# A change to a kernel

A Trainium2 kernel in raw Bass. Each change is traced through the code before it is run; then its result is given, and at the end why.

## The inputs

From the reference program:

~~~python
D_MODEL = 1024
BATCH = 1
SEQ = 128
DEPTH = 1
DEC_BATCH = 1
DEC_SEQ = 512
PAST_LEN = 128
GRID_W = 64
N_HEADS = 8
N_KV_HEADS = 2
GROUP = N_HEADS // N_KV_HEADS
HEAD_DIM = 64
ATTN_WIDTH = N_HEADS * HEAD_DIM
KV_WIDTH = N_KV_HEADS * HEAD_DIM
WINDOW = 128
BLOCK = 128
ROPE_THETA = 10000.0
AXIS_DIM = HEAD_DIM // 2
AXIS_FREQS = AXIS_DIM // 2
CONV_CH = D_MODEL - ATTN_WIDTH
CONV_K = 31
CONV_PAD = CONV_K // 2
IN_WIDTH = ATTN_WIDTH + 2 * KV_WIDTH + 2 * CONV_CH
MIX_WIDTH = ATTN_WIDTH + CONV_CH
N_KEYS = 128
N_EXPERTS = N_KEYS * N_KEYS
PEER_HEADS = 8
PEER_QDIM = 256
PEER_HALF = PEER_QDIM // 2
PEER_TOPK = 16
PEER_TOKEN_BLOCK = 128
EPS = 1e-6
kernel_name = "hybrid_dit_swa_conformer_peer_step"
_drawn_inputs = setup_inputs
def setup_inputs(seed: int = 0) -> dict:
    key = jax.random.key(seed)
    ks = jax.random.split(key, 24)
    f = jnp.float32
    n = lambda k, shape, s: jax.random.normal(k, shape, f) * s
    return {
        "x_prompt": n(ks[0], (BATCH, SEQ, D_MODEL), 1.0),
        "x_sample": n(ks[1], (DEC_BATCH, DEC_SEQ, D_MODEL), 1.0),
        "cache_k": n(ks[2], (DEC_BATCH, DEPTH, PAST_LEN, N_KV_HEADS, HEAD_DIM), 1.0),
        "cache_v": n(ks[3], (DEC_BATCH, DEPTH, PAST_LEN, N_KV_HEADS, HEAD_DIM), 1.0),
        "c": n(ks[4], (DEC_BATCH, D_MODEL), 1.0),
        "c_ctx": n(ks[5], (D_MODEL,), 1.0),
        "norm1": 1.0 + n(ks[6], (DEPTH, D_MODEL), 0.01),
        "norm2": 1.0 + n(ks[7], (DEPTH, D_MODEL), 0.01),
        "w_ada": n(ks[8], (DEPTH, D_MODEL, 6 * D_MODEL), 0.5 * D_MODEL ** -0.5),
        "b_ada": n(ks[9], (DEPTH, 6 * D_MODEL), 0.02),
        "w_in": n(ks[10], (DEPTH, D_MODEL, IN_WIDTH), D_MODEL ** -0.5),
        "w_out": n(ks[11], (DEPTH, MIX_WIDTH, D_MODEL), MIX_WIDTH ** -0.5),
        "q_norm": 1.0 + n(ks[12], (DEPTH, HEAD_DIM), 0.01),
        "k_norm": 1.0 + n(ks[13], (DEPTH, HEAD_DIM), 0.01),
        "attn_sink": n(ks[14], (DEPTH, N_HEADS), 0.5),
        "conv_dw": n(ks[15], (DEPTH, CONV_K, CONV_CH), CONV_K ** -0.5),
        "conv_dw_b": n(ks[16], (DEPTH, CONV_CH), 0.02),
        "conv_ln_g": 1.0 + n(ks[17], (DEPTH, CONV_CH), 0.01),
        "conv_ln_b": n(ks[18], (DEPTH, CONV_CH), 0.02),
        "conv_pw": n(ks[19], (DEPTH, CONV_CH, CONV_CH), CONV_CH ** -0.5),
        "peer_wq": n(ks[20], (DEPTH, D_MODEL, PEER_HEADS * PEER_QDIM), D_MODEL ** -0.5),
        "peer_keys": n(ks[21], (DEPTH, PEER_HEADS, 2, N_KEYS, PEER_HALF), PEER_HALF ** -0.5),
        "peer_u": n(ks[22], (DEPTH, N_EXPERTS, D_MODEL), D_MODEL ** -0.5),
        "peer_v": n(ks[23], (DEPTH, N_EXPERTS, D_MODEL), 1.0),
    }
def setup_inputs(seed=0):
    import zlib
    import numpy as np
    out = dict(_drawn_inputs(seed))
    spreads = {}
    factors = {'cache_k': 3.197,
     'cache_v': 11.356,
     'norm1': 5.718,
     'norm2': 11.131,
     'q_norm': 8.0,
     'k_norm': 5.518,
     'attn_sink': 8.0,
     'conv_dw_b': 4.348,
     'conv_ln_g': 36.58,
     'conv_ln_b': 17.754}
    for name, (base, spread) in spreads.items():
        noise = np.random.default_rng([zlib.crc32(name.encode()), seed]).standard_normal(out[name].shape)
        drawn = base * np.exp(spread * noise) if base else spread * noise
        out[name] = __import__('jax').numpy.asarray(drawn.astype(out[name].dtype))
    for name, factor in factors.items():
        out[name] = (out[name] * factor).astype(out[name].dtype)
    return out
~~~

## The kernel

This version passes the check below. Parts that the changes do not touch are left out, as marked.

~~~python
from contextlib import ExitStack
import concourse.bass as bass
from concourse import mybir
F32 = mybir.dt.float32
F32R = mybir.dt.float32r
BF16 = mybir.dt.bfloat16
U32 = mybir.dt.uint32
ACT = mybir.ActivationFunctionType
ALU = mybir.AluOpType
AX_X = mybir.AxisListType.X
P = 128
D = 1024
DC = D // P
T_L, T_P = 512, 128
N = T_L + T_P
# ... lines 16 to 21 left out
HEADS, KV, HD = 8, 2, 64
QC = HEADS * HD // P
QK = QC + 1
CC = 4
TAPS, PAD = 31, 15
NY = T_L + PAD + T_P
YP = T_L + PAD
# ... lines 29 to 38 left out
EARLY = TOP // 2
# ... lines 40 to 49 left out
RING = 4
N_ADA1, N_IN, N_ADA2, N_PW, N_OUT, N_WQ, N_ADA3 = 16, 14, 24, 4, 8, 16, 8
S_PW, S_OUT, S_WQ, S_ADA3, S_END = 54, 58, 66, 82, 90
ADA_G = 4
N_MID = N_ADA2 // ADA_G
ADA_H = ADA_G // 2
N_HALF = N_ADA2 // ADA_H
GROUPS1 = N_ADA1 // ADA_G
ADA_SEQ = (0, 4, 8, 14)
IN_SEQ = (12, 13)
TURN_BANK = (7, 6, 7, 4)
N_LEAD = 18
IN_KINDS = [("a", 0), ("g", 0), ("a", 1), ("g", 1), ("k", 0), ("a", 2), ("g", 2), ("q", 1), ("q", 2), ("a", 3), ("g", 3), ("q", 3), ("q", 4), ("v", 0)]
PARTNER_RUNS = P // (HD // 4)
# ... lines 64 to 70 stand in the diff
def in_block(b):
    return IN_SEQ[b] if b < 2 else N_LEAD + b - 2 + ADA_H * sum(len(MID_HALVES.get(a, ())) for a in range(b))
def in_done(b):
    return N_LEAD - 1 + b if b < 2 else in_block(b) + 1
def mid_bank(b):
    return 7 if b == N_IN - 1 else 6
def half_block(b, j):
# ... lines 78 to 84 stand in the diff
GSTEPS = SLOTS // 16
NUMBER_STEPS = 2 + len(ID_RUNS)
HEAD_STEPS = 2 * 5 * TILES + len(RUNS) + 5 * TILES + 2
TOP_STEPS = 2 * 5 * TILES + len(RUNS) + 4 * TILES
N_SUMMED = TILES - N_GATHER
GR = 4
GB = 16
JB = 8
# ... lines 93 to 99 left out
def attention_units():
    units = []
    for t, pair in ((TP, 0), (0, 0), (TP, 1), (0, 1), *((t, pair) for t in range(1, T_L // P) for pair in range(QC // 2))):
# ... lines 103 to 106 left out
        elif t == T_L // P - 1:
# ... lines 108 to 116 left out
def build(nc, x_in, wblk, vecs, consts, kctx, vctx, keys, table, ublk, vtab, y_out, o_k, o_v):
    ctx = ExitStack()
    with ctx:
        def sb(name, shape, dt=F32):
            return ctx.enter_context(nc.sbuf_tensor(name, shape, dt))
        def sem(name):
            return ctx.enter_context(nc.semaphore(name))
        x = sb("x", [P, DC, N])
        vec = sb("vec", [P, V_END])
        con = sb("con", [P, C_END])
# ... lines 127 to 140 left out
        rr = sb("rr", [P, QK, KV * TILES])
# ... lines 142 to 162 left out
        z = view(11264, QK, N)
        GLW = PAD + T_L + PAD + T_P + PAD
# ... lines 165 to 173 left out
        kc = view(35072, P)
        vc = view(35200, P)
# ... lines 176 to 178 left out
        rope = view(29296, 2, 2, 512)
# ... lines 180 to 213 left out
        vlo0 = split("vlo0", 35584, [P, D])
        hhi, hlo = split("hhi", 27648, [P, DC, ND]), split("hlo", 30720, [P, DC, ND])
        g_dram = nc.dram_tensor("g_dram", [KEYS // QUAD, P, NG, QUAD * TG], F32).ap()
        psum = ctx.enter_context(nc.psum_tensor("psum", [P, 8, 512], F32))
        def bank(b, n=1):
            return psum[:, b:b + n, :].rearrange("p a n -> p (a n)")
        ld_vec = sem("ld_vec"); ld_x = sem("ld_x"); ld_con = sem("ld_con"); ld_sel = sem("ld_sel"); ld_key = sem("ld_key"); cond_zero = sem("cond_zero"); ones_set = sem("ones_set"); cond_set = sem("cond_set")
# ... lines 221 to 227 stand in the diff
        slot_summed = sem("slot_summed"); less_set = sem("less_set"); exped = sem("exped"); picked = sem("picked"); found = sem("found"); looked = sem("looked")
        ranked = sem("ranked"); folded = sem("folded"); number_step = sem("number_step"); valued = sem("valued"); valued_early = sem("valued_early"); folded_early = sem("folded_early"); h2_tp = sem("h2_tp"); xg_ready = sem("xg_ready"); shift_laid = sem("shift_laid"); q_scaled = sem("q_scaled"); q_shift = sem("q_shift"); mix_hi = sem("mix_hi"); mix_lo = sem("mix_lo"); out_hi = sem("out_hi"); out_lo = sem("out_lo")
        h2_tok = sem("h2_tok"); dve_step = sem("dve_step"); topk_step = sem("topk_step"); paced = sem("paced")
        paced_pool = sem("paced_pool"); by_slot = sem("by_slot"); slot_number = sem("slot_number"); slot_set = sem("slot_set"); tried = sem("tried"); dense_looked = sem("dense_looked"); halves_set = sem("halves_set"); row_numbers_set = sem("row_numbers_set")
        hot_a_set = sem("hot_a_set"); hot_b_set = sem("hot_b_set"); hot_c_set = sem("hot_c_set"); away_set = sem("away_set")
        g_made = sem("g_made"); v_first = sem("v_first"); w_first = sem("w_first"); whi_first = sem("whi_first"); wlo_first = sem("wlo_first"); quad_in = [sem("quad_in0"), sem("quad_in1")]; g_laid = sem("g_laid"); hsplit = sem("hsplit"); uhi_set = sem("uhi_set"); ulo_set = sem("ulo_set")
        vhi_set = sem("vhi_set"); vlo_set = sem("vlo_set"); act_done = sem("act_done"); gel_set = sem("gel_set"); w_set = sem("w_set")
        whi_set = sem("whi_set"); wlo_set = sem("wlo_set"); out_done = sem("out_done"); row_used = sem("row_used")
        ix_copied = sem("ix_copied"); dots = sem("dots"); gelued = sem("gelued"); coef = sem("coef");
        summed = sem("summed"); evacuated = sem("evacuated"); fin_tp = sem("fin_tp"); fin_read = sem("fin_read"); fin_scaled = sem("fin_scaled"); fin_added = sem("fin_added"); stored = sem("stored")
        kv_stored = sem("kv_stored")
        lead_in = [sem(f"lead_in{i}") for i in range(N_LEAD)]
        ring_in = [sem(f"ring_in{i}") for i in range(RING)]
        u_in, v_in, g_in, g_out = ([sem(f"{n}{i}") for i in range(2)] for n in ("u_in", "v_in", "g_in", "g_out"))
        row_in = [sem(f"row_in{i}") for i in range(GR)]
# ... lines 243 to 245 left out
        ident = con[:, C_ID:C_ID + P]
# ... lines 247 to 266 left out
        def _(sp):
            def load(blk, n):
                def one(j, i=None):
                    at = blk + j
                    src = wblk[at] if i is None else wblk[bass.ds(i * RING + at, 1)].rearrange("a p c n -> (a p) c n")
                    sp.wait_ge(blk_done, at - RING + 1 if i is None else i * RING + (at - RING + 1))
                    sp.dma_start(ring[:, at % RING], src).then_inc(ring_in[at % RING], 16)
                whole = n // RING
                with sp.Fori(0, whole) as i:
                    for j in range(RING):
                        one(j, i)
                for j in range(whole * RING, n):
                    one(j)
# ... lines 280 to 292 stand in the diff
            load(S_OUT, S_END - S_OUT)
            vv = vtab.rearrange("(i j two) n -> j i (two n)", i=KEYS, two=2)
            def u_pair(b, r):
                sp.dma_start(uraw[:, b].rearrange("p two c n -> p (two c n)"), ublk[r].rearrange("a p n -> (a p) n")).then_inc(u_in[b], 16)
            def v_pair(b, r):
                sp.dma_start(vraw[:, b].rearrange("p two n -> p (two n)"), vv[r].rearrange("a i n -> (a i) n")).then_inc(v_in[b], 16)
            def weights_quad(b, r, kept):
                sp.dma_start(gin[:, b, 1:, :].rearrange("p g m -> p (g m)"), g_dram[r, :, 1:, :].rearrange("a i g m -> (a i) (g m)")).then_inc(g_in[b], 16)
# ... lines 301 to 365 left out
        def _(pe):
            def weights(seq, i=None):
# ... lines 368 to 371 left out
                pe.wait_ge(ring_in[seq % RING], n if i is None else i * 16 + n)
                return ring[:, seq % RING]
            def ada(seq, b, j0=0, j1=ADA_G):
                for j in range(j0, j1):
                    w = weights(seq + j - j0)
                    for c in range(DC):
                        at = COLS * (c % 4)
                        last = pe.matmul(psum[at:at + COLS, b, j * P:(j + 1) * P], scond[:, c, :], w[:, c, :], start=(c < 4), stop=(c >= DC - 4))
                    last.then_inc(blk_done, 1)
            def ada_turn(rows_, b, g):
                for j in range(ADA_G):
                    col = 2 * (ADA_G * g + j)
                    last = pe.matmul(psum[:, b, col:col + 2], rows_[:, j * P:(j + 1) * P], con[:, C_SEL:C_SEL + 2], start=True, stop=True)
                return last
            def mid_turn(rows_, b):
                for j in range(ADA_G):
                    last = pe.transpose(psum[:, b, j * P:(j + 1) * P], rows_[:, j * P:(j + 1) * P], ident)
                return last
            def both(dst, w, src, l0, p0, start, stop):
                pe.matmul(dst[:, 0:512], w, src[:, l0:l0 + T_L], start=start, stop=stop)
                return pe.matmul(dst[:, 512:N], w, src[:, p0:p0 + T_P], start=start, stop=stop)
            def column_sum(src, chunks, k):
                if k:
                    pe.wait_ge(sums_read, k)
                for c in range(chunks):
                    last = both(stat, ones[:], src[:, c, :], 0, T_L, c == 0, c == chunks - 1)
                last.then_inc(sums, 1)
            def linear(dst, w, src, chunks=DC, p0=T_L, fresh=None, gated=False):
                for c in range(chunks):
                    if fresh is not None:
# ... lines 402 to 404 left out
                    last = both(dst, w[:, c, :], src[:, c, :], 0, p0, c == 0, c == chunks - 1)
# ... lines 406 to 408 left out
            pe.wait_ge(ld_sel, 16)
# ... lines 410 to 412 left out
            def first_chunk(c):
                pe.wait_ge(h_ready, c + 1)
                for b in range(2):
                    w = weights(IN_SEQ[b])
                    last = both(lin[b], w[:, c, :], h[:, c, :], 0, T_L, c == 0, c == DC - 1)
# ... lines 418 to 421 left out
            for k in range(4):
                if k == 2:
                    pe.wait_ge(squares, 2)
                last = both(stat, ones[:], h[:, 4 * (k // 2) + k % 2, :], 0, T_L, k == 0, k == 3)
# ... lines 426 to 432 left out
            pe.wait_ge(mod_set, 1)
# ... lines 434 to 436 left out
            pe.wait_ge(mod_set, 2)
# ... lines 438 to 442 left out
            def root_sums(c):
                pe.wait_ge(lin_act, QK_BLOCK[c] + 1)
                if c:
                    pe.wait_ge(znorm, c)
# ... lines 447 to 449 left out
                for t in range(TILES):
                    at = 2 * P + KV * (TILES * c + t)
                    last = pe.matmul(psum[:, 5, at:at + KV], zsq[:, c % 2, t * P:(t + 1) * P], con[:, C_SUM:C_SUM + KV], start=True, stop=True)
                last.then_inc(root_summed, 1)
            def spread_root(c):
                pe.wait_ge(rooted, c + 1)
                if c:
                    pe.wait_ge(znorm, c)
# ... lines 458 to 460 left out
            pe.wait_ge(mod_set, GROUPS1)
            ada(half_block(1, 0), 7, 0, ADA_H)
            for b, (kind, _) in enumerate(IN_KINDS):
# ... lines 464 to 467 left out
                if kind == "v":
                    for t in range(TILES):
# ... lines 470 to 474 left out
                        if t == 0:
                            root_sums(QK - 1)
                        if t == TILES - 2:
                            spread_root(QK - 1)
                else:
                    for c in range(DC):
                        last = both(lin[b % 2], w[:, c, :], h[:, c, :], 0, T_L, c == 0, c == DC - 1)
# ... lines 482 to 485 left out
                        if c == 2 and b == QK_BLOCK[QK - 1]:
                            root_sums(QK - 2)
                        if c == 6 and b == QK_BLOCK[QK - 1]:
                            spread_root(QK - 2)
                if b in MID_TURN:
                    pe.wait_ge(row_copied, GROUPS1 + MID_TURN[b] + 1)
                    pe.wait_ge(mod_set, GROUPS1 + MID_TURN[b])
                    mid_turn(modrow[1][:, MID_TURN[b] % 2], mid_bank(b)).then_inc(ada_tp, 1)
                for j, i in enumerate(MID_HALVES.get(b, ())):
                    ada(half_block(b, j), 7, ADA_H * (i % 2), ADA_H * (i % 2 + 1))
# ... lines 496 to 501 stand in the diff
                    pe.wait_ge(sums_read, 3)
                for cc in range(2):
                    k = 2 * un + cc
                    if k >= 2:
                        pe.wait_ge(sc_read, 2 * k - 2)
                    for at, own, t0, m in spans:
                        for g in range(KV):
                            part = slice(HD * g, HD * g + HD)
                            kt = z[part, 0, t0 * P:(t0 + m) * P] if own else kc[part, :]
                            last = pe.matmul(psum[:, 4 + 2 * cc + g, at * P:(at + m) * P], z[part, 1 + 2 * pair + cc, t * P:(t + 1) * P], kt,
                                             start=True, stop=True)
                    last.then_inc(sc_done, 1)
            def turned(un):
# ... lines 515 to 517 left out
                pe.wait_ge(rd_set, un + 1)
                for cc in range(2):
                    last = pe.transpose(psum[:, 1 + 2 * (un % 2), (2 + cc) * P:(3 + cc) * P], spread_rd[:, un % 2, cc, :], ident)
                last.then_inc(rd_turned, 1)
                pe.wait_ge(ex_done, un + 1)
                for j in range(4):
# ... lines 524 to 526 left out
                    for b in range(nk):
                        last = pe.transpose(psum[:, 2 * (k % 2), b * P:(b + 1) * P], sm[un % 3][:, j, b * P:(b + 1) * P], ident)
                    last.then_inc(tp_done, 1)
            def values(un):
# ... lines 531 to 533 left out
                for at, own, t0, m in spans:
                    for j in range(m):
                        for g in range(KV):
                            v = vtok[:, t0 + j, HD * g:HD * g + HD] if own else vc[:, HD * g:HD * g + HD]
                            last = pe.matmul(psum[HD * g:HD * g + HD, 1 + 2 * (un % 2), 0:2 * P], v,
                                             pt[:, un % 2, at + j, 2 * g:2 * g + 2].rearrange("p h n -> p (h n)"),
                                             start=(kb == 0), stop=(kb == nk - 1))
                        kb += 1
                last.then_inc(pv_done, 1)
            def conv_sum(src, b, chunks):
                for c in range(chunks):
# ... lines 545 to 552 stand in the diff
            pe.wait_ge(conv_step, CC * TAP_OPS)
            conv_sum(y, 2, CC)
            pe.wait_ge(qk_ready, QK)
            for un in range(N_UNITS):
                if un + 2 < N_UNITS:
                    score(un + 2)
                if un == 0:
                    pe.wait_ge(sums_read, 2)
# ... lines 561 to 589 left out
            pe.wait_ge(mod_set, GROUPS1 + N_MID)
            for j in range(N_OUT):
                out_block(j)
            def early_queries(j):
                pe.wait_ge(lin_dve, N_OUT + j)
                w = weights(S_WQ + j)
                for c in range(DC):
                    if j == 0:
                        pe.wait_ge(xg_ready, c + 1)
                    pe.matmul(lin[j][:, 0:T_L], w[:, c, :], xg[:, c, 0:T_L], start=(c == 0), stop=(c == DC - 1))
                    last = pe.matmul(lin[j][:, T_L:N + 2], w[:, c, :], xg[:, c, T_L:N + 2], start=(c == 0), stop=(c == DC - 1))
                    if j == 0 and c == 3:
                        pe.wait_ge(piled, DC - 2)
                        both(stat, ones[:], h[:, 0, :], 0, T_L, True, False)
                        pe.wait_ge(squares, 3 + DC)
                        both(stat, ones[:], h[:, DC - 1, :], 0, T_L, False, True).then_inc(sums, 1)
# ... lines 606 to 609 left out
            def key_scores(b, i=None):
                at = b % RING
                pe.wait_ge(lin_act, N_IN + N_PW + b + 1 if i is None else i * RING + (N_IN + N_PW + b + 1))
                if i is None:
# ... lines 614 to 617 left out
                kt = keyT[:, b, :] if i is None else keyT[:, bass.ds(i * RING + b, 1), :].rearrange("p a n -> p (a n)")
                for k, t in enumerate(ORDER):
                    b0 = 4 + 2 * (b % 2) + k // 4
                    last = pe.matmul(psum[:, b0, (k % 4) * P:(k % 4 + 1) * P], q[:, at, t * P:(t + 1) * P], kt, start=True, stop=True)
# ... lines 622 to 633 left out
            def tile_turn(k):
                t = ORDER[k]
                for half in range(2):
                    for c in range(4):
                        last = pe.transpose(psum[:, 2 + half, c * P:(c + 1) * P], h[:, 4 * half + c, t * P:(t + 1) * P], ident)
# ... lines 639 to 644 left out
            pe.wait_ge(row_copied, GROUPS1 + (N_ADA2 + N_ADA3) // ADA_G)
# ... lines 646 to 649 left out
            for k in range(N_DENSE):
# ... lines 651 to 653 left out
                pe.transpose(psum[:, SLOT_BANK[k], 0:P], ef[:, N_GATHER + k, :], ident)
                pe.transpose(psum[:, SLOT_BANK[k], P:2 * P], gw[:, N_GATHER + k, :], ident).then_inc(by_slot, 1)
            pe.wait_ge(mod_set, GROUPS1 + 1 + N_MID)
            pe.wait_ge(h2_tok, 2 * N_GATHER)
            early = [(n, c, k) for n in range(2) for c in range(DC) for k in range(3)]
            for b in range(ND // 4):
# ... lines 660 to 664 left out
                for m in range(4):
                    last = pe.matmul(psum[:, 4 + b % 4, m * P:(m + 1) * P], hot_a[:, b % 4, m, :], hot_b[:, b % 4, m, :], start=True, stop=True)
# ... lines 667 to 671 left out
                if b >= ND // 8:
                    n, c, k = early[b - ND // 8]
                    w, m = ((uhi[:, n], hhi), (uhi[:, n], hlo), (ulo[:, n], hhi))[k]
                    last = pe.matmul(psum[:, n, 0:ND], w[:, c, :], m[:, c, :], start=(c == 0 and k == 0), stop=(c == DC - 1 and k == 2))
                    if c == DC - 1 and k == 2:
                        last.then_inc(act_done, 1)
            def activations(n, jj):
# ... lines 679 to 683 left out
                for c in range(DC):
                    for w, m in ((uhi[:, b], hhi), (uhi[:, b], hlo), (ulo[:, jj % 4], hhi)):
                        last = pe.matmul(psum[:, b, 0:ND], w[:, c, :], m[:, c, :], start=(m_ == 0), stop=(m_ == 3 * DC - 1))
                        m_ += 1
                last.then_inc(act_done, 1)
            def outputs(n, jj, start, stop):
# ... lines 690 to 692 left out
                for t in range(N_DENSE):
                    part = slice(t * P, (t + 1) * P)
                    for half in range(2):
                        cols = slice(512 * half, 512 * (half + 1))
                        for k, (w, m) in enumerate(((whi[:, b], vhi[:, b]), (whi[:, b], vlo[:, r]), (wlo[:, r], vhi[:, b]))):
                            last = pe.matmul(psum[:, 2 + 2 * t + half, :], w[:, part], m[:, cols], start=start and k == 0, stop=stop and k == 2)
# ... lines 699 to 752 left out
        def _(act):
            def add_shift(half, col, chunks=range(DC)):
                for c in chunks:
                    act.wait_ge(scaled, DC * half + c + 1)
                    act.activation(h[:, c, 0:T_L], h[:, c, 0:T_L], ACT.Identity, bias=mod[:, col + c, 0:1])
                    act.activation(h[:, c, T_L:N], h[:, c, T_L:N], ACT.Identity, bias=mod[:, col + c, 1:2]).then_inc(h_ready, 1)
# ... lines 759 to 766 left out
            def copy_rows(done, dst, b):
                act.wait_ge(blk_done, done)
                act.copy(dst, psum[:, b, :]).then_inc(row_copied, 1)
# ... lines 770 to 778 left out
            def fetch_partners(c):
                act.wait_ge(znorm, c + 1)
                if c >= 2:
                    act.wait_ge(qk_ready, c - 1)
                run = HD // 4
                for r in range(PARTNER_RUNS):
                    act.dma_start(rope[run * r:run * (r + 1), c % 2, 1, :], z[run * (r ^ 1):run * (r ^ 1) + run, c, 0:T_L]).then_inc(partners_in[c % 2], 16)
            for b, (kind, c) in enumerate(IN_KINDS):
                act.wait_ge(blk_done, in_done(b))
                src = lin[b % 2][:, 0:N]
                if kind == "v":
                    act.copy(vtok.rearrange("p t n -> p (t n)"), src).then_inc(lin_act, 1)
                elif kind in "kq":
                    act.copy(z[:, c, :], src)
                    if c >= 2:
                        act.wait_ge(root_summed, c - 1)
                    act.activation(zsq[:, c % 2, :], src, ACT.Square).then_inc(lin_act, 1)
                else:
                    left, right, func = (ga, gap, ACT.Copy) if kind == "a" else (gg, ggp, ACT.Sigmoid)
                    act.activation(left[:, c, :], src[:, 0:T_L], func)
                    act.activation(right[:, c, :], src[:, T_L:N], func).then_inc(lin_act, 1)
                if b in MID_TURN:
                    g = MID_TURN[b]
                    act.wait_ge(ada_tp, GROUPS1 + g + 1)
# ... lines 803 to 808 left out
                    last.then_inc(mod_set, 1)
# ... lines 810 to 812 left out
                for c, at in enumerate((5, 8, 9, 11, 12)):
                    if b == at:
                        act.wait_ge(root_inverse, c + 1)
                        if c >= 2:
                            act.wait_ge(spread, c - 1)
                        act.activation(roots[:, c % 2, :].rearrange("p (t d) -> p t d", d=HD), rr[:, c, :].unsqueeze(2).broadcast_to([P, KV * TILES, HD]), ACT.Sqrt)\
                            .then_inc(rooted, 1)
# ... lines 820 to 827 left out
            def lay(un):
# ... lines 829 to 831 left out
                act.wait_ge(rd_turned, un + 1)
                act.copy(turned_rd[:, un % 2].rearrange("p c n -> p (c n)"), psum[:, 1 + 2 * (un % 2), 2 * P:4 * P]).then_inc(rd_laid, 1)
                if un >= 2:
                    act.wait_ge(pv_done, un - 1)
                for j in range(4):
                    k, at = 4 * un + j, 2 * (j % 2) + j // 2
                    act.wait_ge(tp_done, k + 1)
                    act.copy(pt[:, un % 2, 0:nk, at, :], psum[:, 2 * (k % 2), 0:nk * P].rearrange("p (k n) -> p k n", k=nk)).then_inc(tp_read, 1)
# ... lines 840 to 847 left out
            def gate(c):
                act.wait_ge(yscaled, c + 1)
                act.activation(y[:, c, :], y[:, c, :], ACT.Silu, bias=V(V_LB + c), scale=V(V_LG + c)).then_inc(y_ready, 1)
            for c in range(CC):
                gate(c)
            act.dma_start(o_k, z[:, 0, T_L:N]).then_inc(kv_stored, 16)
# ... lines 854 to 869 left out
            for j in range(N_OUT):
# ... lines 871 to 875 left out
                act.activation(xg[:, j, T_L:N], x[:, j, T_L:N], ACT.Copy, scale=gain[:, 1, 1, j:j + 1]).then_inc(xg_ready, 1)
            act.wait_ge(inverse, 3)
            act.activation(rb[:, 0:N], rb[:, 0:N], ACT.Sqrt).then_inc(root, 1)
            def finish_query(j):
# ... lines 880 to 884 left out
                act.activation(q[:, j, T_L:N], q[:, j, T_L:N], ACT.Identity, bias=qshift[:, j, 1:2]).then_inc(lin_act, 1)
# ... lines 886 to 904 left out
            def sum_slots(head, tiles):
                for k in tiles:
                    t = N_GATHER + k
                    act.wait_ge(valued, head * TILES + k + 1)
                    for pick in range(TOP):
                        at = head * TOP + pick
                        src = hit_early[:, t, :, pick] if pick < EARLY else hit_late[:, t, :, pick - EARLY]
# ... lines 912 to 923 left out
            def token_rows(k):
                for half in range(2):
                    act.wait_ge(h2_tp, 2 * k + half + 1)
                    act.copy(h2tok[:, k, 512 * half:512 * (half + 1)], psum[:, 2 + half, :]).then_inc(h2_tok, 1)
# ... lines 928 to 945 left out
            for k in range(N_DENSE):
                t = ORDER[N_GATHER + k]
                act.wait_ge(by_slot, k + 1)
                act.copy(eT[:, t * P:(t + 1) * P], psum[:, SLOT_BANK[k], 0:P]).then_inc(slot_number, 1)
                act.copy(gT[:, t * P:(t + 1) * P], psum[:, SLOT_BANK[k], P:2 * P])
                act.activation(gnT[:, t * P:(t + 1) * P], psum[:, SLOT_BANK[k], P:2 * P], ACT.Copy, scale=-1.0).then_inc(slot_set, 1)
            def distance(b):
# ... lines 953 to 955 left out
                act.activation(away[:, b % 4, :], con[:, C_IOTA:C_IOTA + KEYS], ACT.Abs, bias=e2T[:, col:col + 1], scale=-1.0).then_inc(away_set, 1)
# ... lines 957 to 969 left out
            def gelu(n, jj):
                act.wait_ge(act_done, n + 1)
                act.activation(wgt[:, jj % 4, :], psum[:, jj % 2, 0:ND], ACT.Gelu).then_inc(gel_set, 1)
# ... lines 973 to 977 left out
            for b in range(ND // 4):
# ... lines 979 to 987 left out
                act.copy(gbuf[:, group % 2, :, 4 * m:4 * m + 4],
                         psum[:, 4 + b % 4, :].rearrange("p (t k) -> p k t", t=4)).then_inc(g_laid, 1)
# ... lines 990 to 1044 left out
            def scale_out(n, turned):
                k = N_GATHER + n
                act.wait_ge(fin_tp, turned)
                for j in range(4):
                    act.activation(scaled_out[:, 4 * n + j, :], psum[:, final_bank(k, 1), j * P:(j + 1) * P], ACT.Copy, scale=final_x(k, 4 + j)[1]).then_inc(fin_scaled, 1)
# ... lines 1050 to 1058 left out
        def _(v):
# ... lines 1060 to 1065 left out
            def read_mod(k, b, n, col):
                v.wait_ge(ada_tp, GROUPS1 - 1 + k)
                bias = V(V_BADA + col, n).unsqueeze(2).broadcast_to([P, n, 2])
                v.tensor_tensor(mod[:, col:col + n, :], psum[:, b, 0:2 * n].rearrange("p (c k) -> p c k", k=2), bias, ALU.add).then_inc(mod_set, 1)
                v.wait_ge(mod_set, GROUPS1 - 1 + k)
            def norm_gain(half, scale_col, norm_col):
                for k in range(2):
                    step(v.scalar_tensor_tensor(out=gain[:, half, k, :], in0=mod[:, scale_col:scale_col + DC, k], scalar=1.0,
                                                in1=V(norm_col, DC), op0=ALU.add, op1=ALU.mult))
                settle()
            def inverse_mean(k, r, src, width):
                v.wait_ge(sums, k)
                v.tensor_scalar(r, src, 1.0 / width, EPS, ALU.mult, ALU.add).then_inc(sums_read, 1)
                v.wait_ge(sums_read, k)
                v.reciprocal(r, r).then_inc(inverse, 1)
            def read_pair(g):
# ... lines 1082 to 1084 left out
                v.tensor_tensor(mod[:, 0:2 * DC, :].rearrange("p (s c) k -> p s c k", s=2)[:, :, pair, :],
                                psum[:, TURN_BANK[g], 2 * ADA_G * g:2 * ADA_G * (g + 1)].rearrange("p (s c k) -> p s c k", s=2, c=2), bias, ALU.add).then_inc(mod_set, 1)
                v.wait_ge(mod_set, g + 1)
                step(v.scalar_tensor_tensor(out=gain[:, 0, :, pair], in0=mod[:, M_SC1 + 2 * g:M_SC1 + 2 * g + 2, :].rearrange("p c k -> p k c"), scalar=1.0,
                                            in1=V(V_NORM1 + 2 * g, 2).unsqueeze(1).broadcast_to([P, 2, 2]), op0=ALU.add, op1=ALU.mult))
                settle()
            def rms_scale(half, root_k, chunks=range(DC)):
                v.wait_ge(root, root_k)
                for c in chunks:
                    v.scalar_tensor_tensor(out=h[:, c, 0:T_L], in0=x[:, c, 0:T_L], scalar=gain[:, half, 0, c:c + 1], in1=rb[:, 0:T_L],
                                           op0=ALU.mult, op1=ALU.mult)
                    v.scalar_tensor_tensor(out=h[:, c, T_L:N], in0=x[:, c, T_L:N], scalar=gain[:, half, 1, c:c + 1], in1=rb[:, T_L:N],
                                           op0=ALU.mult, op1=ALU.mult).then_inc(scaled, 1)
            def taps(c, k0, k1):
                for k in range(k0, k1):
                    src, dst = gl[:, c, k:k + NY], rb if k % 2 else y[:, c, :]
                    w = V(V_CW + TAPS * c + k)
                    if k == 0:
                        ins = v.tensor_scalar(dst, src, w, V(V_CB + c), ALU.mult, ALU.add)
                    elif k == 1:
                        v.wait_ge(conv_step, TAP_OPS * c)
                        ins = v.tensor_scalar(dst, src, w, None, ALU.mult)
                    else:
                        v.wait_ge(conv_step, TAP_OPS * c + k - 1)
                        ins = v.scalar_tensor_tensor(out=dst, in0=src, scalar=w, in1=dst, op0=ALU.mult, op1=ALU.add)
                    ins.then_inc(conv_step, 1)
                if k1 == TAPS:
                    v.wait_ge(conv_step, TAP_OPS * c + TAPS)
                    v.tensor_tensor(y[:, c, :], y[:, c, :], rb, ALU.add).then_inc(conv_step, 1)
            def gate(c, ready):
                v.wait_ge(lin_act, ready)
                step(v.tensor_tensor(gl[:, c, PAD:PAD + T_L], ga[:, c], gg[:, c], ALU.mult))
                step(v.tensor_tensor(gl[:, c, 2 * PAD + T_L:GLW - PAD], gap[:, c], ggp[:, c], ALU.mult))
                settle()
# ... lines 1119 to 1132 left out
            step(v.memset(gl[:, :, PAD + T_L:2 * PAD + T_L], 0.0))
            step(v.memset(gl[:, :, GLW - PAD:], 0.0))
            def inverse_root(c):
                v.wait_ge(root_summed, c + 1)
                at = 2 * P + KV * TILES * c
                step(v.tensor_scalar(rr[:, c, :], psum[:, 5, at:at + KV * TILES], 1.0 / HD, EPS, ALU.mult, ALU.add))
                settle()
                v.reciprocal(rr[:, c, :], rr[:, c, :]).then_inc(root_inverse, 1)
            def unit_root(c):
                v.wait_ge(spread, c + 1)
                v.scalar_tensor_tensor(out=z[:, c, :], in0=z[:, c, :], scalar=V(V_QG if c else V_KG), in1=stat[:, 0:N],
                                       op0=ALU.mult, op1=ALU.mult).then_inc(znorm, 1)
                v.wait_ge(znorm, c + 1)
# ... lines 1146 to 1156 stand in the diff
            gate(1, 4)
            taps(1, 0, 18)
            inverse_root(0)
# ... lines 1160 to 1189 stand in the diff
                if un >= 3:
                    v.wait_ge(tp_done, 4 * (un - 2))
                    v.wait_ge(ex_done, un - 2)
                sink = V(V_SINK + 4 * pair, 4)
                for j in range(4):
                    v.wait_ge(sc_done, 2 * un + j // 2 + 1)
                    v.tensor_tensor_reduce(out=sm[b][:, j, 0:w], in0=psum[:, 4 + j, 0:w], in1=con[:, C_MASK + m0 * P:C_MASK + m0 * P + w], scale=SCALE,
                                           scalar=sink[:, j:j + 1], op0=ALU.add, op1=ALU.max, accum_out=mx[:, b, j:j + 1]).then_inc(sc_read, 1)
                v.wait_ge(sc_read, 4 * un + 4)
                step(v.tensor_scalar(nm[:, b, :], mx[:, b, :], -1.0, None, ALU.mult))
                v.tensor_tensor(sd[:, b, :], sink, mx[:, b, :], ALU.subtract).then_inc(mx_ready, 1)
            def reciprocals(un):
# ... lines 1202 to 1207 left out
                if un >= 2:
                    v.wait_ge(rd_turned, un - 1)
                v.tensor_copy(spread_rd[:, un % 2].rearrange("p c (g d) -> p (c g) d", g=KV), rd[:, b, :].unsqueeze(2).broadcast_to([P, 4, HD])).then_inc(rd_set, 1)
            def mixed(un):
                t, pair, _, _, _ = UNITS[un]
                v.wait_ge(rd_laid, un + 1)
                v.wait_ge(pv_done, un + 1)
                v.tensor_tensor(mix[:, 2 * pair:2 * pair + 2, t * P:(t + 1) * P], psum[:, 1 + 2 * (un % 2), 0:2 * P].rearrange("p (h n) -> p h n", h=2),
                                turned_rd[:, un % 2], ALU.mult).then_inc(attn_ready, 1)
# ... lines 1217 to 1220 left out
            v.tensor_scalar(rb, bank(2, 2)[:, 0:NY], 1.0 / (CC * P), None, ALU.mult).then_inc(sums_read, 1)
            for un in range(N_UNITS):
# ... lines 1223 to 1231 left out
                if un == SQ_UNIT - 3:
                    v.wait_ge(centred, CC)
                    step(v.tensor_tensor(ysq, y, y, ALU.mult))
# ... lines 1235 to 1242 left out
                if un == SQ_UNIT:
                    v.wait_ge(sums, 3)
                    v.tensor_scalar(rb, stat[:, 0:NY], 1.0 / (CC * P), EPS, ALU.mult, ALU.add).then_inc(sums_read, 1)
# ... lines 1246 to 1251 left out
            for c in range(CC):
                v.tensor_tensor(y[:, c, :], y[:, c, :], rb, ALU.mult).then_inc(yscaled, 1)
            mixed(N_UNITS - 1)
            v.wait_ge(mod_set, GROUPS1 + N_MID)
# ... lines 1256 to 1259 left out
            for c in range(DC):
                v.wait_ge(mix_hi, c + 1)
                src = mix[:, c] if c < QC else lin[c % 2][:, 0:N]
                v.tensor_tensor(mlo[:, c], src, mhi[:, c].bitcast(F32), ALU.subtract).then_inc(mix_lo, 1)
                if QC + 1 <= c <= QC + 2:
                    out_rest(c - QC - 1)
            for j in range(N_OUT):
                v.wait_ge(blk_done, S_OUT + j + 1)
                for c0, c1, at, k in ((0, N // 2, 0, 0), (N // 2, T_L, 512, 0), (T_L, N, 512 + T_L - N // 2, 1)):
                    last = v.scalar_tensor_tensor(out=x[:, j, c0:c1], in0=lin[j % 2][:, at:at + c1 - c0], scalar=mod[:, M_G1 + j, k:k + 1], in1=x[:, j, c0:c1],
                                                  op0=ALU.mult, op1=ALU.add)
# ... lines 1271 to 1282 left out
            def scale_query(j):
                v.wait_ge(q_shift, j + 1)
                v.tensor_tensor(q[:, j, :], lin[j][:, 0:N], rb[:, 0:N], ALU.mult).then_inc(q_scaled, 1)
# ... lines 1286 to 1297 left out
            def search(i, first):
# ... lines 1299 to 1305 left out
                def ranked_pair(best8, next8, index8, index_next8, src, rest, read=None):
                    for t in range(TILES):
                        tk(v.max(best8(t), src(t)))
                    own(1)
                    for t in range(TILES):
                        if t == 1:
                            own(1)
                        tk(v.match_replace(rest(t), best8(t), src(t), -3e38))
                    for t in range(TILES):
                        tk(v.max_index(index8(t), best8(t), src(t)))
                    own(TILES)
                    for t in range(TILES):
                        tk(v.max(next8(t), rest(t)))
                        if t == 0 and read is not None:
                            own(1)
                            read()
                    if read is None:
# ... lines 1323 to 1325 left out
                    for t in range(TILES):
                        if t == 1 and read is not None:
                            own(1)
                        tk(v.max_index(index_next8(t), next8(t), rest(t)))
                for s_ in range(2):
                    def sc(t):
                        return psum[:, 4 + 2 * s_ + t // 4, (t % 4) * P:(t % 4 + 1) * P]
# ... lines 1333 to 1370 left out
            v.tensor_copy(count, con[:, C_AT:C_AT + CAND].unsqueeze(2).broadcast_to([P, CAND, EARLY])).then_inc(topk_step, 1)
# ... lines 1372 to 1374 left out
            def tried_numbers(k):
                t = N_GATHER + k
                for hit, place, n in ((hit_early, place_early, N_EARLY), (hit_late, place_late, CAND)):
                    v.tensor_tensor(hit[:, t], place[:, t], eid[:, t, 0:n].unsqueeze(2).broadcast_to([P, n, EARLY]), ALU.mult).then_inc(tried, 1)
# ... lines 1379 to 1464 left out
            def weigh(n, jj):
# ... lines 1466 to 1469 left out
                v.tensor_tensor(wb, wb, gin[:, jj // QUAD, :, m * TG:(m + 1) * TG], ALU.mult).then_inc(w_set, 1)
            def dot(n, jj, k, e):
                sl = 2 * jj + e
                v.wait_ge(row_in[sl % GR], 8 * n - 8 * (jj % (GR // 2)) + 16)
                v.scalar_tensor_tensor(out=rows[:, sl % GR, 0:D], in0=rows[:, sl % GR, 0:D], scalar=1.0, in1=h2tok[:, k, :],
                                       op0=ALU.mult, op1=ALU.mult, accum_out=av[:, sl:sl + 1]).then_inc(dots, 1)
            def add_row(n, jj, k, e, fresh=False):
                sl = 2 * jj + e
                v.wait_ge(coef, 2 * n + (e + 1))
                if fresh:
                    v.tensor_scalar(accs[k][:, e, :], rows[:, sl % GR, D:2 * D], cf[:, sl:sl + 1], None, ALU.mult).then_inc(row_used, 1)
                    return
                v.wait_ge(row_used, 2 * n + e)
                v.scalar_tensor_tensor(out=accs[k][:, e, :], in0=rows[:, sl % GR, D:2 * D], scalar=cf[:, sl:sl + 1], in1=accs[k][:, e, :],
                                       op0=ALU.mult, op1=ALU.add).then_inc(row_used, 1)
            def first_block():
# ... lines 1486 to 1492 left out
                v.tensor_tensor(wb[:, per:], wb[:, per:], gin[:, 0, per:, 0:TG], ALU.mult).then_inc(w_first, 1)
# ... lines 1494 to 1499 left out
                v.tensor_tensor(wb[:, 0:per], wb[:, 0:per], gin[:, 0, 0:per, 0:TG], ALU.mult).then_inc(w_set, 1)
# ... lines 1501 to 1543 left out
            def take(k, half, turned):
                v.wait_ge(fin_tp, turned)
                for j in range(4):
                    xc, scale = final_x(k, 4 * half + j)
                    v.scalar_tensor_tensor(out=xc, in0=psum[:, final_bank(k, half), j * P:(j + 1) * P], scalar=scale, in1=xc, op0=ALU.mult, op1=ALU.add).then_inc(fin_read, 1)
# ... lines 1549 to 1556 left out
        def _(pool):
# ... lines 1558 to 1560 left out
            pool.tensor_scalar(quarter_bias[:], V(V_BADA, 48), 0.25, None, ALU.mult).then_inc(quarter_set, 1)
            def look_up(i, order, hit_early, hit_late, half_early, half_late):
# ... lines 1563 to 1567 left out
                pool.tensor_scalar(bestf[:, :, 0, :], bestf[:, :, 0, :], float(KEYS), None, ALU.mult).then_inc(number_step, 1)
# ... lines 1569 to 1583 left out
                pool.tensor_tensor(hit_early[:, part], place_early[:, part], eid[:, part, 0:N_EARLY].unsqueeze(3).broadcast_to(each), ALU.mult).then_inc(valued_early, 1)
                for k, t in enumerate(order):
                    pool.tensor_tensor(hit_late[:, t], place_late[:, t], eid[:, t, :].unsqueeze(2).broadcast_to([P, CAND, EARLY]), ALU.mult).then_inc(valued, 1)
# ... lines 1587 to 1618 left out
            pool.wait_ge(ada_tp, GROUPS1 + 1 + N_MID)
            pool.wait_ge(hsplit, 2)
            pool.wait_ge(h2_tok, 2 * N_GATHER)
            for k in range(N_DENSE):
                pool.wait_ge(halves_set, k + 1)
                for b in range(k * P // 4, (k + 1) * P // 4):
# ... lines 1625 to 1634 left out
                    for m in range(hot_a_split(b)):
                        last = pool.tensor_scalar(hot_a[:, b % 4, m, :], con[:, C_IOTA:C_IOTA + KEYS], e1T[:, col + m:col + m + 1], None, ALU.is_equal)
# ... lines 1637 to 1650 left out
                    pool.wait_ge(fin_scaled, 4 * n + j + 1)
                    xc, _ = final_x(N_GATHER + n, 4 + j)
                    pool.tensor_tensor(xc, xc, scaled_out[:, 4 * n + j, :], ALU.add).then_inc(fin_added, 1)
    return nc
def constants():
    import numpy as np
    con = np.zeros((P, C_END), np.float32)
    con[:, C_ID:C_ID + P] = np.eye(P)
# ... lines 1659 to 1664 stand in the diff
    con[:, C_IOTA:C_IOTA + KEYS] = np.arange(KEYS)
    con[:, C_AT:C_AT + CAND] = rank_ranges()
    for g in range(KV):
        con[HD * g:HD * g + HD, C_SUM + g] = 1.0
    inv = (np.float32(10000.0) ** (-np.arange(quarter, dtype=np.float32) / np.float32(quarter))).astype(np.float32)
    t = np.arange(T_L)
    place = np.stack([t // 64, t % 64]).astype(np.float32)
    d = np.arange(P) % HD
    ang = place[d // (2 * quarter)] * inv[d % quarter][:, None]
    con[:, C_COS:C_COS + T_L] = np.cos(ang)
    first = (np.arange(P) % (2 * quarter) < quarter)[:, None]
    con[:, C_SIN:C_SIN + T_L] = np.where(first, -np.sin(ang), np.sin(ang))
    return con
def kernel(x_prompt, x_sample, cache_k, cache_v, c, c_ctx, norm1, norm2, w_ada, b_ada, w_in, w_out, q_norm, k_norm, attn_sink,
# ... lines 1679 to 1695 left out
    order = [pairs[(j - 1) * P:j * P] if kind == "q" else np.arange(starts[kind] + j * P, starts[kind] + (j + 1) * P) for kind, j in IN_KINDS]
    ada = blocks(a["ada"])
    win = blocks(a["win"][:, np.concatenate(order)])
    pair_of = [np.r_[2 * g:2 * g + 2, DC + 2 * g:DC + 2 * g + 2] for g in range(GROUPS1)]
# ... lines 1700 to 1723 left out
    ins = {
# ... lines 1725 to 1727 left out
        "consts": constants(),
        "kctx": np.ascontiguousarray(np.asarray(cache_k[0, 0]).reshape(P, kvw).T),
        "vctx": np.ascontiguousarray(np.asarray(cache_v[0, 0]).reshape(P, kvw)),
# ... lines 1731 to 1745 left out
    return by_token(got["y_out"][:, :, T_L:]), by_token(got["y_out"][:, :, :T_L]), new_k, new_v
~~~

## The check

Each version is built for the chip and then run in the instruction-level simulator with its race detector on. The run must end, and the outputs must be finite and agree with the reference within bounds. A version can fail by a data race, a semaphore race, a deadlock, NaN or inf, wrong values, a read of memory that it has not written, or a refusal by the build. The simulator fills memory that was never written with NaN and refuses most reads of bytes that still belong to an earlier tile. The race detector takes semaphore waits and drains, with what follows from them, as order. Queue order serves between TensorE's matmuls and transposes, except in the row-tile case below; on another engine it does not order a compute instruction's write after an earlier compute instruction's read, whatever the distance. It also counts as data races, when nothing orders them, two engines on one PSUM bank and 32-partition quadrant, reads included; two matmuls from different row tiles of one tiling mode into one bank and quadrant; and two Pool instructions in which different Q7 cores both read or both write the same 16 partitions, the cores being counted from each operand's start partition. A wait on an engine's compute instruction covers its earlier compute instructions. Most reads of SBUF or PSUM bytes last written under another tensor's name are refused, padding included.

## Change 1, to the kernel above

~~~diff
--- before.py
+++ after.py
@@ -64,7 +64,7 @@
 QK_BLOCK = [b for b, (kind, _) in enumerate(IN_KINDS) if kind in "kq"]
 SUM_AFTER = {0: 5, 1: 8, 2: 9}
 SPREAD_IN = {6: 0, 9: 1, 10: 2}
-PARTNERS_BEHIND = {6: 0, 9: 1, 10: 2, 12: 3, 13: 4}
+PARTNERS_BEHIND = {6: 0, 9: 1, 10: 2, 12: 3}
 MID_HALVES = {b: (b - 1,) for b in range(1, N_HALF + 1)}
 MID_COPY = {b: b // 2 - 1 for b in range(2, N_HALF + 1, 2)}
 MID_TURN = {b: b // 2 - 1 for b in range(3, N_HALF + 2, 2)}
@@ -78,7 +78,7 @@
     return (in_block(b) + 1 if b > 1 else N_LEAD) + ADA_H * j
 V_NORM1, V_NORM2, V_BADA, V_COND, V_QG, V_KG, V_CW, V_CB, V_LG, V_LB, V_SINK = 0, 8, 16, 64, 80, 81, 82, 206, 210, 214, 218
 V_END = V_SINK + HEADS
-C_ID, C_SEL, C_MASK, C_IOTA, C_SUM, C_COS, C_SIN, C_AT = 0, 128, 130, 770, 898, 900, 1412, 1924
+C_ID, C_SEL, C_SWAP, C_MASK, C_IOTA, C_SUM, C_COS, C_SIN, C_AT = 0, 128, 130, 258, 898, 1026, 1028, 1540, 2052
 C_END = C_AT + CAND
 COLS = 32
 M_SH1, M_SC1, M_G1, M_SH2, M_SC2, M_G2 = (8 * i for i in range(6))
@@ -221,7 +221,7 @@
         mod_set = sem("mod_set"); quarter_set = sem("quarter_set"); row_copied = sem("row_copied"); ada_tp = sem("ada_tp"); blk_done = sem("blk_done")
         squares = sem("squares"); sums = sem("sums"); sums_read = sem("sums_read"); inverse = sem("inverse"); root = sem("root"); piled = sem("piled"); x_squared = sem("x_squared")
         scaled = sem("scaled"); h_ready = sem("h_ready"); lin_act = sem("lin_act"); lin_dve = sem("lin_dve"); spread = sem("spread")
-        znorm = sem("znorm"); rd_set = sem("rd_set"); rd_turned = sem("rd_turned"); rd_laid = sem("rd_laid"); root_summed = sem("root_summed"); root_inverse = sem("root_inverse"); rooted = sem("rooted"); partners_in = [sem("partners_in0"), sem("partners_in1")]; turned_by_sin = sem("turned_by_sin"); qk_ready = sem("qk_ready"); sc_done = sem("sc_done")
+        znorm = sem("znorm"); rd_set = sem("rd_set"); rd_turned = sem("rd_turned"); rd_laid = sem("rd_laid"); root_summed = sem("root_summed"); root_inverse = sem("root_inverse"); rooted = sem("rooted"); partners_in = [sem("partners_in0"), sem("partners_in1")]; turned_by_sin = sem("turned_by_sin"); last_swapped = sem("last_swapped"); qk_ready = sem("qk_ready"); sc_done = sem("sc_done")
         sc_read = sem("sc_read"); mx_ready = sem("mx_ready"); ex_done = sem("ex_done"); p_ready = sem("p_ready"); tp_done = sem("tp_done")
         tp_read = sem("tp_read"); pv_done = sem("pv_done"); attn_ready = sem("attn_ready"); conv_step = sem("conv_step")
         centred = sem("centred"); yscaled = sem("yscaled"); y_ready = sem("y_ready"); sk_done = sem("sk_done"); sk_read = sem("sk_read")
@@ -280,13 +280,13 @@
             sp.dma_start(vec[:], vecs).then_inc(ld_vec, 16)
             sp.dma_start(lead[0], wblk[0]).then_inc(lead_in[0], 16)
             sp.dma_start(x[:], x_in).then_inc(ld_x, 16)
-            sp.dma_start(con[:, 0:C_MASK], consts[:, 0:C_MASK]).then_inc(ld_sel, 16)
+            sp.dma_start(con[:, 0:C_SWAP], consts[:, 0:C_SWAP]).then_inc(ld_sel, 16)
             for j in range(1, N_LEAD):
                 sp.dma_start(lead[j], wblk[j]).then_inc(lead_in[j], 16)
             sp.wait_ge(blk_done, ADA_G)
             for at in range(N_LEAD, N_LEAD + RING):
                 sp.dma_start(ring[:, at % RING], wblk[at]).then_inc(ring_in[at % RING], 16)
-            for dst, src in ((con[:, C_MASK:], consts[:, C_MASK:]), (kc, kctx), (vc, vctx)):
+            for dst, src in ((con[:, C_SWAP:], consts[:, C_SWAP:]), (kc, kctx), (vc, vctx)):
                 sp.dma_start(dst, src).then_inc(ld_con, 16)
             load(N_LEAD + RING, S_OUT - N_LEAD - RING)
             sp.dma_start(keyT, keys).then_inc(ld_key, 16)
@@ -496,6 +496,9 @@
                 for c, at in SUM_AFTER.items():
                     if b == at:
                         root_sums(c)
+            pe.wait_ge(znorm, QK)
+            pe.wait_ge(mod_set, GROUPS1 + N_MID - 1)
+            pe.matmul(psum[:, 6, :], con[:, C_SWAP:C_SWAP + P], z[:, QK - 1, 0:T_L], start=True, stop=True).then_inc(last_swapped, 1)
             def score(un):
                 t, pair, spans, _, _ = UNITS[un]
                 if un == SQ_UNIT + 3:
@@ -545,8 +548,8 @@
                     pe.matmul(psum[:, b, :], ones[:], src[:, c, 0:512], start=(c == 0), stop=(c == chunks - 1))
                     last = pe.matmul(psum[:, b + 1, 0:NY - 512], ones[:], src[:, c, 512:NY], start=(c == 0), stop=(c == chunks - 1))
                 last.then_inc(sums, 1)
-            pe.wait_ge(znorm, QK)
             pe.wait_ge(mod_set, GROUPS1 + N_MID)
+            pe.wait_ge(turned_by_sin, QK - 1)
             score(0)
             score(1)
             pe.wait_ge(lin_act, N_IN)
@@ -1146,11 +1149,17 @@
                 if c >= 2:
                     v.wait_ge(qk_ready, c - 1)
                 step(v.tensor_tensor(rope[:, c % 2, 0, :], z[:, c, 0:T_L], con[:, C_COS:C_COS + T_L], ALU.mult))
-            def place_turn(c):
-                v.wait_ge(partners_in[c % 2], 16 * PARTNER_RUNS * (c // 2 + 1))
-                v.tensor_tensor(rope[:, c % 2, 1, :], rope[:, c % 2, 1, :], con[:, C_SIN:C_SIN + T_L], ALU.mult).then_inc(turned_by_sin, 1)
+            def place_turn(c, nth=None):
+                nth = c if nth is None else nth
+                if c < QK - 1:
+                    v.wait_ge(partners_in[c % 2], 16 * PARTNER_RUNS * (c // 2 + 1))
+                    partners = rope[:, c % 2, 1, :]
+                else:
+                    v.wait_ge(last_swapped, 1)
+                    partners = psum[:, 6, :]
+                v.tensor_tensor(rope[:, c % 2, 1, :], partners, con[:, C_SIN:C_SIN + T_L], ALU.mult).then_inc(turned_by_sin, 1)
                 settle()
-                v.wait_ge(turned_by_sin, c + 1)
+                v.wait_ge(turned_by_sin, nth + 1)
                 v.tensor_tensor(z[:, c, 0:T_L], rope[:, c % 2, 0, :], rope[:, c % 2, 1, :], ALU.add).then_inc(qk_ready, 1)
             gate(0, 2)
             taps(0, 0, TAPS)
@@ -1160,30 +1169,31 @@
             taps(1, 18, 27)
             unit_root(0)
             taps(1, 27, TAPS)
+            gate(2, 7)
+            taps(2, 0, 12)
             place_turn(0)
-            gate(2, 7)
-            taps(2, 0, 17)
+            taps(2, 12, 17)
             inverse_root(1)
             taps(2, 17, 25)
             unit_root(1)
             taps(2, 25, 28)
             inverse_root(2)
             taps(2, 28, TAPS)
-            place_turn(1)
             unit_root(2)
             gate(3, 11)
             taps(3, 0, 6)
-            place_turn(2)
+            place_turn(1)
             taps(3, 6, 15)
             inverse_root(3)
+            place_turn(2)
             taps(3, 15, 20)
             unit_root(3)
             taps(3, 20, 26)
             inverse_root(4)
-            place_turn(3)
             taps(3, 26, TAPS)
             unit_root(4)
-            place_turn(4)
+            place_turn(4, 3)
+            place_turn(3, 4)
             def mask_and_max(un):
                 _, pair, _, m0, nk = UNITS[un]
                 w, b = nk * P, un % 3
@@ -1659,6 +1669,7 @@
     for j in range(0, P, COLS):
         con[j, C_SEL] = con[j + 1, C_SEL + 1] = 1.0
     quarter = HD // 4
+    con[np.arange(P) ^ quarter, C_SWAP + np.arange(P)] = 1.0
     q, k = np.arange(P)[:, None], np.arange(P)[None, :]
     con[:, C_MASK + P:C_MASK + 2 * P] = np.where(k >= q, 0.0, MASKED)
     con[:, C_MASK + 3 * P:C_MASK + 4 * P] = np.where(k <= q, 0.0, MASKED)
~~~

### Trace

1. The diff in order.
 - `PARTNERS_BEHIND` loses `13: 4`, so ACT no longer fetches partners for chunk 4.
 - The constants gain `C_SWAP` at 130. Every later offset grows by 128, so `con` grows by 512 bytes per partition.
 - A semaphore `last_swapped` is added.
 - The two `con` DMAs split at `C_SWAP`.
 - PE gains two waits and a matmul into bank 6.
 - The `znorm` wait moves up, and a `turned_by_sin` wait comes before `score(0)`.
 - `place_turn` takes `nth` and, for chunk 4, reads PSUM bank 6.
 - The DVE order of gates, taps and turns shifts, and chunk 4 is turned before chunk 3.
 - `constants()` fills the swap matrix.

2. Do the offsets tile without overlap? C_SWAP is 130..257. C_MASK at 258 takes 640, to 898. IOTA takes 128, to 1026. SUM takes 2, to 1028. COS takes 512, to 1540, and SIN ends at 2052, which is C_AT. The first DMA still covers columns 0..129 on `ld_sel`, and the rest rides on `ld_con`. The allocation of the other tensors is left out, so no total can be formed; 512 bytes is small growth.

3. Is the swap the same permutation as the fetch? `con[np.arange(P) ^ quarter, C_SWAP + np.arange(P)] = 1.0` with quarter = 16 puts a 1 at row m^16 of column m. A matmul gives lhsT.T @ rhs, so out[m] = z[m^16]. The DMA wrote run r from run `r ^ 1` with run = 16, which is the same mapping. The sign stays in C_SIN. Each output is one value plus zeros.

4. Who has written the matmul's operands? `z[:, 4, 0:T_L]` comes from `unit_root(4)`, whose instruction increments `znorm` to 5, and PE waits `znorm >= QK` = 5. The C_SWAP columns come with the same DMA as C_COS and C_SUM. DVE multiplies by C_COS in `unit_root(0..3)` and PE multiplies by C_SUM in `root_sums`, both before this point. The `ld_con` wait itself is in left-out lines, but those reads already need the whole transfer. The output is 512 fp32 columns, one bank, which is a legal matmul output.

5. Is bank 6 free when PE writes it? N_ADA2 = 24, so N_MID = 6 and N_HALF = 12. MID_TURN is {3:0, 5:1, 7:2, 9:3, 11:4, 13:5}. `mid_bank` gives 7 for b = 13 and 6 for the others, so the last turn in bank 6 is b = 11, index 4. ACT's increment after reading it takes `mod_set` to 4+5 = 9. The new wait is `GROUPS1 + N_MID - 1` = 9, exactly that reader. Turn 5 may still be read by ACT, but in bank 7. `root_sums` names bank 5, and the half blocks use bank 7.

6. Does `score(0)` overwrite bank 6 before DVE has read it? Score writes banks 4 + 2*cc + g, so 4..7. PE waits `turned_by_sin >= QK - 1` = 4. Increments come in program order from chunks 0, 1, 2, then chunk 4, so the fourth is the multiply that reads `psum[:, 6, :]`. Bank 7 is covered by `mod_set >= 10`. The banks under `stat` were last read by `unit_root(4)`, and PE has already passed `znorm` 5. A collision here would be the hardware error that the Trainium skill's PSUM page describes; the count excludes it.

7. Formerly `znorm` 5 came after `place_turn(3)`; now chunk 3 is turned last. What do the two early scores read? Unit 0 is (TP, 0): prompt columns, which `place_turn` never writes. Unit 1 is (0, 0): key chunk 0 and query chunks 1 and 2. The adds of `place_turn(0..2)` precede the fourth `turned_by_sin` increment on DVE, and a wait on an engine's compute instruction covers its earlier compute instructions. Pair 1 starts with `score(2)`, behind `pe.wait_ge(qk_ready, QK)`.

8. Are the `nth` counts right? `place_turn(4, 3)` waits `turned_by_sin` for 4 and `place_turn(3, 4)` for 5, each its own increment. For chunk 4, `rope[:, 0, 1]` is overwritten after `place_turn(2)`'s add read it. `unit_root(4)` waited `qk_ready >= 3`, which that add supplied. The cosine product in `rope[:, 0, 0]` is a `step`, and `settle()` precedes the add. The add overwrites `z[:, 4]`, which PE read; `last_swapped >= 1` stands before it. DVE has one PSUM input and one SBUF input, which the PSUM page allows.

9. Does DVE's new order close a cycle with ACT and PE? The fetches still issued are 0, 1, 2 and 3.
 - `place_turn(0)` now comes after `gate(2, 7)`. That needs ACT through block 6, whose fetch 0 waits for `znorm` 1 from `unit_root(0)`, earlier on DVE.
 - `unit_root(2)` waits `qk_ready` 1, which `place_turn(0)` already gave.
 - `gate(3, 11)` needs block 10's ACT output. Fetch 1 behind block 9 needs `znorm` 2, given. Fetch 2 behind block 10 needs `znorm` 3 and `qk_ready` 1, both issued before.
 - `place_turn(1)` then needs fetch 1, also issued.
 - `inverse_root(3)` needs `root_sums(3)` inside PE block 12, which needs `lin_act` 12. ACT reaches that with no need of `qk_ready` 2.
 - `place_turn(2)` needs fetch 2. `unit_root(3)` needs `qk_ready` 2, given, and spread 4, which follows from `root_inverse` 4.

10. The tail: `inverse_root(4)` follows `unit_root(3)`, so PE's `znorm` 4 for `root_sums(4)` is met. ACT at block 12 needs `root_inverse` 5, `znorm` 4 and `qk_ready` 2, none of which depends on `place_turn(3)`. `unit_root(4)` needs spread 5 from PE's v block and `qk_ready` 3. PE then swaps, DVE turns chunk 4, and chunk 3 waits for 256 on `partners_in[1]`, which fetches 1 and 3 fill. No cycle appears.

11. Are the partner DMAs still separated? Fetch 2 shares `partners_in[0]` and `rope[:, 0, 1]` with fetch 0, and waits `qk_ready` 1. Fetch 3 shares with fetch 1 and waits `qk_ready` 2. Since `qk_ready` rises in the order 0, 1, 2, each wait means the buffer's earlier user. Reading `z[:, 3]` by fetch 3 precedes the last add through the 256 wait.

12. What went with the removed fetch? ACT loses a wait on `znorm` 5 and `qk_ready` 3 behind block 13. The later ACT work shown (`lay`, the conv gates) waits on PE or DVE results made after the last turn. Lines 820 to 827 are left out and are not judged. Moved taps keep their own `conv_step` counts, since chunk order is unchanged.

13. The riskiest new access is bank 6, written by PE and read by DVE between ACT's turns and the scores. `mod_set` 9, `last_swapped` 1 and `turned_by_sin` 4 close it on all sides. No fault follows from the printed lines; the remaining doubt is left-out code that leaned on ACT's dropped wait. The forecast is that the version passes.

Verdict before the run: it passes the check (chance of passing: 85 in 100).

### Result

The version passed the check.

## Why change 1 passed

A near version deadlocked:

~~~text
DeadlockException: Deadlock detected!
simulate(): machine quiescent with 55 timeline(s) still parked — deadlock:
  core 0 I-1204: parked on SemWait { wait: SyncWait { sync_type: semaphore, id: 134, ant_name: Some("turned_by_sin"), wait_mode: sem_ge_imm, wait_value: Some(5), wait_reg: None }, receive_overhead_ns: 29 }
  core 0 I-4275: parked on SemWait { wait: SyncWait { sync_type: semaphore, id: 139, ant_name: Some("mx_ready"), wait_mode: sem_ge_imm, wait_value: Some(1), wait_reg: None }, receive_overhead_ns: 8 }
[cut]
~~~

From that version to this one:

~~~diff
--- before.py
+++ after.py
@@ -550,5 +550,5 @@
                 last.then_inc(sums, 1)
             pe.wait_ge(mod_set, GROUPS1 + N_MID)
-            pe.wait_ge(turned_by_sin, QK)
+            pe.wait_ge(turned_by_sin, QK - 1)
             score(0)
             score(1)
@@ -1150,5 +1150,6 @@
                     v.wait_ge(qk_ready, c - 1)
                 step(v.tensor_tensor(rope[:, c % 2, 0, :], z[:, c, 0:T_L], con[:, C_COS:C_COS + T_L], ALU.mult))
-            def place_turn(c):
+            def place_turn(c, nth=None):
+                nth = c if nth is None else nth
                 if c < QK - 1:
                     v.wait_ge(partners_in[c % 2], 16 * PARTNER_RUNS * (c // 2 + 1))
@@ -1159,5 +1160,5 @@
                 v.tensor_tensor(rope[:, c % 2, 1, :], partners, con[:, C_SIN:C_SIN + T_L], ALU.mult).then_inc(turned_by_sin, 1)
                 settle()
-                v.wait_ge(turned_by_sin, c + 1)
+                v.wait_ge(turned_by_sin, nth + 1)
                 v.tensor_tensor(z[:, c, 0:T_L], rope[:, c % 2, 0, :], rope[:, c % 2, 1, :], ALU.add).then_inc(qk_ready, 1)
             gate(0, 2)
@@ -1192,6 +1193,6 @@
             taps(3, 26, TAPS)
             unit_root(4)
-            place_turn(4)
-            place_turn(3)
+            place_turn(4, 3)
+            place_turn(3, 4)
             def mask_and_max(un):
                 _, pair, _, m0, nk = UNITS[un]
~~~

Chunk 4 is now turned before chunk 3, so the `turned_by_sin` count after a turn is no longer always the chunk number plus one. `place_turn(4, 3)` makes the fourth increment and `v.wait_ge(turned_by_sin, nth + 1)` asks for 4. `place_turn(3, 4)` makes the fifth and asks for 5.

The near version kept `c + 1`, so its `place_turn(4)` waited for 5 after only four increments (chunks 0, 1, 2, 4). The fifth comes from `place_turn(3)`, later in the same DVE stream, so it could never issue. The message shows `turned_by_sin` parked at `wait_value: Some(5)`. It names no engine: this DVE wait asked for 5, and PE's old `pe.wait_ge(turned_by_sin, QK)` also asked for 5. The `mx_ready` wait for 1 fits, since `mask_and_max` follows the turns.

PE's old value alone would not deadlock, since all five increments would arrive once DVE went on (not run). `QK - 1` suffices because the fourth increment is the multiply that reads bank 6, before `score(0)` overwrites it. The deciding rule comes from the code: a wait needs its count to be reachable from instructions not queued behind it.

On a chip. No chip run of this version is shown, and a pass in the simulator leaves that open.

The trace in hindsight. Step 8 decided it: it counts 4 and 5 for the two last turns, "each its own increment", the very place where the near version parked. Step 6 supports it with PE's count of 4. The pass settles, for the simulator, the doubt in step 12 about ACT's dropped waits and the open space total in step 2. Step 2's space, step 4's `ld_con` wait, step 7's columns for the first two units and step 8's `settle()` rest partly on left-out lines. Step 13 ranks bank 6 as the riskiest access; the near run instead shows a deadlock on `turned_by_sin` while the DVE wait was not yet renumbered, a point that step 8 had already closed for this version.

To carry over. When a change reorders calls that share one counting semaphore, recount each wait by the call's position in the stream, since a wait on a count supplied only later on the same queue hangs.
